# A change to a kernel

A Trainium2 kernel in raw Bass. Each change is traced through the code before it is run; then its result is given, and at the end why.

## The inputs

From the reference program:

~~~python
D_MODEL = 1024
BATCH = 1
SEQ = 512
DEPTH = 2
GRID_W = 64
CTX_LEN = 256
EPS = 1e-6
CONV_DIM = 512
CONV_WIDTH = 31
MLSTM_HEADS = 4
MLSTM_QK = 64
MLSTM_V = 128
MLSTM_CHUNK = 64
AB_SIZES = (CONV_DIM, CONV_DIM, MLSTM_HEADS * MLSTM_QK, MLSTM_HEADS * MLSTM_QK,
            MLSTM_HEADS * MLSTM_V, MLSTM_HEADS * MLSTM_V, 4 * MLSTM_HEADS)
AB_IN = sum(AB_SIZES)
AB_OUT = CONV_DIM + MLSTM_HEADS * MLSTM_V
MLA_HEADS = 16
MLA_Q_LORA = 512
MLA_KV_LORA = 256
MLA_NOPE = 64
MLA_ROPE = 32
MLA_V = 64
MLA_QK = MLA_NOPE + MLA_ROPE
MLA_IN = MLA_Q_LORA + MLA_KV_LORA + MLA_ROPE
ROPE_BASE = 10000.0
ATTN_BLOCK = 128
FFN_DIM = 2816
FFN_CONV_WIDTH = 3
DA_HEADS = 4
DA_HEAD_DIM = 64
DA_V_DIM = 2 * DA_HEAD_DIM
DA_QK = 2 * DA_HEADS * DA_HEAD_DIM
DA_WIDTH = DA_HEADS * DA_V_DIM
DIL_GROUPS = ((128, 1), (512, 4), (2048, 16))
DB_HEADS = 8
DB_HEAD_DIM = 64
DB_WIDTH = DB_HEADS * DB_HEAD_DIM
N_BRANCH = 2
FFN_HIDDEN = -(-8 * D_MODEL // (3 * 256)) * 256
Q_BLOCK = 128
def setup_inputs(seed=0):
    out = dict(first_inputs(seed))
    for name, value in second_inputs(seed + 1).items():
        if name != "x":
            out[name + "_2"] = value
    return out
def setup_inputs(seed=0):
    import zlib
    import numpy as np
    out = dict(_drawn_inputs(seed))
    spreads = {}
    factors = {'ab_ln_b': 4.162,
     'mla_q_norm': 8.0,
     'mla_q_gain': 8.0,
     'mla_k_gain': 8.0,
     'ffn_conv_b': 4.343}
    for name, (base, spread) in spreads.items():
        noise = np.random.default_rng([zlib.crc32(name.encode()), seed]).standard_normal(out[name].shape)
        drawn = base * np.exp(spread * noise) if base else spread * noise
        out[name] = jnp.asarray(drawn.astype(out[name].dtype))
    for name, factor in factors.items():
        out[name] = (out[name] * factor).astype(out[name].dtype)
    return out
~~~

## The kernel

This version passes the check below. Parts that the changes do not touch are left out, as marked.

~~~python
from contextlib import ExitStack
import concourse.bass as bass
import numpy as np
from concourse import mybir
F32 = mybir.dt.float32
F32R = mybir.dt.float32r
ACT = mybir.ActivationFunctionType
ALU = mybir.AluOpType
AX_X = mybir.AxisListType.X
P = 128
D = 1024
KD = D // P
# ... lines 13 to 96 left out
def program(nc, stream, ada, xT, cT, cond, lam, pcol, cmat, trope, brope, bmask, out):
    with ExitStack() as ctx:
# ... lines 99 to 110 left out
        w_raw = sb("w_raw", [P, SLOTS + 1, KD * P])
# ... lines 112 to 472 left out
        of = flat(attP)[:, 2 * T:3 * T]
# ... lines 474 to 696 left out
                    if p == 0:
                        body(Lin(None, 0, 1), copies=call - 2)
                        act_combos_high(act, call)
                        for j in range(2, PLAIN - 1):
                            body(Lin(None, 0, j))
                        body(Lin(None, 0, PLAIN - 1), before_fast=SECTIONS[sec][2])
                        for i in range(2, 4):
                            act_block_high(act, SECTIONS[sec][2], i)
                    act_section(act, sec)
                    if p + 1 < len(PIECES):
                        for m in range(2, KD):
                            act_hi_part(act, g0 + 2 * nj + m)
                        for i in range(4):
                            act_block_high(act, SECTIONS[sec + 1][2], i)
                        continue
                else:
                    items(act, nj - (p == 0), SLOTS, body, j0 + (p == 0))
                if p + 1 < len(PIECES):
                    act_out(act, g0 + 2 * nj)
                elif post is None:
                    act_permute(act, g0 + 2 * nj)
                else:
                    act_out_squares(act, g0 + 2 * nj, 2, post, tile_of(f), n)
        def dve_ffn(dve, call, n, conv, layer, out_body, last_body, last_norm):
            for p, (j0, nj) in enumerate(PIECES):
                g0 = g_piece(call, p)
                if p:
                    dve.wait_ge(chunk_done, done(g0 - 1))
                def body(j, between=None):
                    g = (j - j0) * 2 + g0
                    s = j % SLOTS
                    J = j + call * F_TILES
                    if conv:
                        w = [dcol("ffn_w", j + (layer * 3 + i) * F_TILES) for i in range(3)]
                        dve.wait_ge(*ev(g))
                        cj = cbuf[:, s, 0:n]
                        dve.tensor_scalar(cj, gpad[:, s, 1:1 + n], w[1], dcol("ffn_b", j + layer * F_TILES), ALU.mult, ALU.add
                                          ).then_inc(dve_step, 1)
                        dve.wait_ge(dve_step, v(J * 2 + 1))
                        dve.scalar_tensor_tensor(cj, gpad[:, s, 0:n], w[0], cj, ALU.mult, ALU.add).then_inc(dve_step, 1)
                        dve.wait_ge(dve_step, v(J * 2 + 2))
                        dve.scalar_tensor_tensor(cj, gpad[:, s, 2:2 + n], w[2], cj, ALU.mult, ALU.add).then_inc(conv_ready, 1)
                        dve.wait_ge(gelu_ready, v(J + 1))
                    else:
                        dve.wait_ge(chunk_done, done(g))
                        dve.wait_ge(act_lo, v(J + 1))
                        dve.tensor_tensor(cbuf[:, s, 0:n], bank[g % SLOTS][:, 0:n], rstd, ALU.mult).then_inc(evac[g % SLOTS], 1)
                        if between is not None:
                            between()
                        dve.wait_ge(gelu_ready, v(J + 1))
                    dve.wait_ge(chunk_done, done(g + 1))
                    dve.wait_ge(act_lo, v(J + 1))
                    dve.tensor_tensor(vbuf[:, s, 0:n], bank[(g + 1) % SLOTS][:, 0:n], cbuf[:, s, 0:n], ALU.mult).then_inc(evac[(g + 1) % SLOTS], 1)
                    dve.wait_ge(act_hi, v(J + 1))
                    o = bass.ds(v((j - j0) * T), n)
                    dve.tensor_tensor(b_lo[:, o], vbuf[:, s, 0:n], b_hi[:, o].bitcast(F32), ALU.subtract).then_inc(act_lo, 1)
                if call in FAST:
                    sec = section_no(call, p)
                    if p == 0:
                        first = SECTIONS[sec][2]
                        def beside_last_plain():
                            dve_combos_low(dve, call, 2, 4)
                            dve_block_low(dve, first, 1)
                        body(Lin(None, 0, 0))
                        dve_first_combo(dve, call)
                        body(Lin(None, 0, 1), lambda: dve_more_combos(dve, call))
                        dve_last_combo(dve, call)
                        for j in range(2, PLAIN - 1):
                            body(Lin(None, 0, j))
                        dve_combos_low(dve, call, 0, 2)
                        dve_block_sums(dve, first)
                        body(Lin(None, 0, PLAIN - 1), beside_last_plain)
                        dve_last_sum(dve, first)
                        for i in (2, 3):
                            dve_block_low(dve, first, i)
                    dve_section(dve, sec)
                    if p + 1 < len(PIECES):
                        for m in range(KD):
                            out_body(p, g0 + 2 * nj, Lin(None, 0, m))
                            if m == 4:
# ... lines 777 to 783 stand in the diff
                    items(dve, nj, SLOTS, body, j0)
                if p + 1 == len(PIECES):
                    for m in range(KD):
                        last_body(g0 + 2 * nj, m)
                        if m == 1 and not conv:
                            dve_add_floor(dve, last_norm, call - 2)
                        dve_add_square(dve, last_norm, m, n)
                        if last_norm == "mixpre0":
                            dve_weighed(dve, "mixpre0", "mix_pre", 0, m)
                else:
                    items(dve, KD, SLOTS, lambda m: out_body(p, g0 + 2 * nj, m))
        FAST = (2, 3)
        PLAIN = 4
        SECTIONS, FAST_PAIRS = [], []
        for _call in FAST:
            for _p, (_j0, _nj) in enumerate(PIECES):
                _first = PLAIN if _p == 0 else 0
                SECTIONS.append((_call, _p, len(FAST_PAIRS), _nj - _first))
                FAST_PAIRS += [(_call, _j0 + _j, g_piece(_call, _p) + 2 * _j, len(SECTIONS) - 1) for _j in range(_first, _nj)]
        PRODUCTS = 7
        def section(n):
            sec = FAST_PAIRS[n][3]
            _, _, n0, count = SECTIONS[sec]
            return FAST_PAIRS[n0][2], n0, n0 + count - 1
        def fast_range(sec):
            _, _, n0, count = SECTIONS[sec]
            return FAST_PAIRS[n0][2], FAST_PAIRS[n0][2] + 2 * count
        def chunk_of(n):
            return FAST_PAIRS[n][2]
        def raw_place(n, e):
            g0, n0, _ = section(n)
# ... lines 815 to 821 stand in the diff
            return block_lo, len(BY_POOL) * n + BY_POOL.index(i) + 1
# ... lines 823 to 828 stand in the diff
        h_kept, combo_made, combo_hi, combo_lo = sem("h_kept"), sem("combo_made"), sem("combo_hi"), sem("combo_lo")
        def raw_half(n, e, k):
            return w_raw[:, raw_place(n, e), k * HALF_K:(k + 1) * HALF_K]
        def block_source(n, i):
            return (raw_half(n, 0, 0), pS[:, 0:HALF_K], pS[:, HALF_K:], role_bank(n, 0), raw_half(n, 1, 0),
                    raw_half(n, 0, 1), raw_half(n, 1, 1))[i]
        def block_at(n, i):
            if i == 6:
                return w_hi6[:, :], w_lo6[:, :]
            s, o = (section(n)[0] + i // 2) % SLOTS, i % 2 * HALF_K
            return w_hi[:, s, o:o + HALF_K], w_lo[:, s, o:o + HALF_K]
        kept = [view(8192 + i * HALF_T, HALF_T) for i in range(2)]
        def role_bank(n, role):
            return bank[(fast_range(FAST_PAIRS[n][3])[1] + role) % SLOTS]
        def bank_set(n):
            n0 = section(n)[1]
            return pT[:, (n - n0) % 2 * 512:(n - n0) % 2 * 512 + HALF_T], pO[:, 0:HALF_T], role_bank(n, 1)[:, 0:HALF_T]
        def left_by_plain(n, role):
            g0, _, _ = section(n)
            g1 = fast_range(FAST_PAIRS[n][3])[1]
            return [ev(g) for g in range(g0 - SLOTS, g0) if (g - g1 - role) % SLOTS == 0][0]
        h_copy = [under[:, 2 + i, 2048:4096].rearrange("p (a b) -> p a b", b=T) for i in range(2)]
        combo = [view(4096 + i * 1024, 4, HALF_T) for i in range(4)]
        _places = [xc_t[:, i * 512:(i + 1) * 512] for i in range(4)] + [attP_t[:, i * 512:(i + 1) * 512] for i in range(3)]
        _places += [attT_t[:, i * 512:(i + 1) * 512] for i in range(3)] + [combo_rest[:, :], attA_t[:, 1024:1536], hsum_t[:, 0:512]]
        _places += [arena_t[:, 0:512], arena_t[:, 512:1024], arena_u[:, :]]
        def combo_at(i, half):
            return _places[4 * i + 2 * half], _places[4 * i + 2 * half + 1]
        def moving(i, kt):
            if i in (0, 3, 5):
                row, c0 = {0: (kt, 0), 3: (4 + kt, HALF_T), 5: (4 + kt, 0)}[i]
                return rows(*H, T, row, c0, c0 + HALF_T)
            hi, lo = combo_at({1: 0, 2: 1, 4: 2, 6: 3}[i], kt // 2)
            o = kt % 2 * HALF_T
            return hi[:, o:o + HALF_T], lo[:, o:o + HALF_T]
        def pe_product(pe, n, i):
            call, _, g, _ = FAST_PAIRS[n]
            g0, n0, last_ = section(n)
            pe.wait_ge(*low_made(n, i))
            if i in (1, 2, 4, 6):
                pe.wait_ge(combo_lo, 8 * FAST.index(call) + 2 * {1: 0, 2: 1, 4: 2, 6: 3}[i] + 2)
            place = (0, 1, 0, 1, 0, 2, 0)[i]
            if i == 0 and n - 2 >= n0:
                pe.wait_ge(*ev(chunk_of(n - 2) + 1))
            elif i == 1 and n > n0:
                pe.wait_ge(parts_added, 3 * (n - 1) + 2)
            elif i > 1:
                pe.wait_ge(part_kept, 4 * n + {2: 1, 3: 2, 4: 3, 5: 1, 6: 4}[i])
            dst, (wh, wl) = bank_set(n)[place], block_at(n, i)
            for kt in range(4):
                (hh, hl), o = moving(i, kt), slice(kt * P, (kt + 1) * P)
                begin = kt == 0 and i in (0, 1)
                pe.matmul(dst, wh[:, o], hh, start=begin, stop=False, skip_group_check=True)
                pe.matmul(dst, wh[:, o], hl, start=False, stop=False, skip_group_check=True)
                last = pe.matmul(dst, wl[:, o], hh, start=False, stop=(kt == 3), skip_group_check=True)
            if i == 6:
                last.then_inc(chunk_done, 2)
            else:
                last.then_inc(product_done, 1)
        def act_block_high(act, n, i):
            g0, n0, _ = section(n)
            if i in (0, 6):
                act.wait_ge(landed[raw_place(n, i // 6)], 16 * raw_count(n, i // 6))
            elif i < 5:
                act.wait_ge(sums_made, 4 * n + (0, 3, 4, 4, 2)[i])
            if i == 6:
                if n:
                    act.wait_ge(chunk_done, done(chunk_of(n - 1) + 1))
            elif n == n0:
                act.wait_ge(chunk_done, done(g0 - SLOTS + i // 2))
            else:
                act.wait_ge(product_done, 6 * (n - 1) + i + 1)
            act.activation(block_at(n, i)[0], block_source(n, i), ACT.Copy).then_inc(block_hi, 1)
        def pool_block_low(pool, n, i):
            pool.wait_ge(block_hi, PRODUCTS * n + i + 1)
            hi, lo = block_at(n, i)
            pool.tensor_tensor(lo, block_source(n, i), hi.bitcast(F32), ALU.subtract).then_inc(block_lo, 1)
        def dve_block_low(dve, n, i):
            dve.wait_ge(block_hi, PRODUCTS * n + i + 1)
            hi, lo = block_at(n, i)
            dve.tensor_tensor(lo, block_source(n, i), hi.bitcast(F32), ALU.subtract).then_inc(sum_low, 1)
        def pool_pair_counted(pool, n):
            g = chunk_of(n)
            pool.wait_ge(*low_made(n, 6))
            pool.sem_inc(hi_ready, 2)
            pool.sem_inc(lo_ready, 2)
            for e in range(2):
                pool.sem_inc(raw_full[(g + e) % SLOTS], 16)
        def pool_section(pool, sec):
            _, _, n0, count = SECTIONS[sec]
            for n in range(n0, n0 + count):
                for i in BY_POOL:
                    pool_block_low(pool, n, i)
                    if i == 0 and n > n0:
                        pool_pair_counted(pool, n - 1)
            pool_pair_counted(pool, n0 + count - 1)
        def dve_block_sums(dve, n):
            a = raw_half(n, 0, 0)
            c, d = (raw_half(n, 1, k) for k in range(2))
# ... lines 928 to 934 stand in the diff
            dve.tensor_tensor(block_source(n, 2), block_source(n, 1), a, ALU.subtract).then_inc(sums_made, 1)
        def dve_last_sum(dve, n):
            if n == section(n)[1]:
                dve.wait_ge(*left_by_plain(n, 0))
            dve.wait_ge(sums_made, 4 * n + 3)
            dve.tensor_tensor(block_source(n, 3), raw_half(n, 0, 1), block_source(n, 2), ALU.subtract).then_inc(sums_made, 1)
        def act_h_copy(act, l, k0, k1):
            for kt in range(k0, k1):
                act.activation(h_copy[kt // 4][:, kt % 4, :], x[:, kt, :], ACT.Identity, scale=col("ffn_pre", l * KD + kt)).then_inc(h_kept, 1)
        def dve_first_combo(dve, call):
            c = FAST.index(call)
            low = h_copy[0]
            dve.wait_ge(h_kept, KD * c + 4)
            dve.tensor_tensor(combo[0], low[:, :, HALF_T:T], low[:, :, 0:HALF_T], ALU.subtract).then_inc(combo_made, 1)
        def dve_more_combos(dve, call):
            c = FAST.index(call)
            low, high = h_copy
            left, right = slice(0, HALF_T), slice(HALF_T, T)
            dve.wait_ge(h_kept, KD * c + KD)
            dve.tensor_tensor(combo[2], high[:, :, right], low[:, :, right], ALU.subtract).then_inc(combo_made, 1)
            dve.wait_ge(combo_made, 4 * c + 1)
            dve.tensor_tensor(combo[1], high[:, :, right], combo[0], ALU.subtract).then_inc(combo_made, 1)
        def dve_last_combo(dve, call):
            c = FAST.index(call)
            dve.wait_ge(combo_made, 4 * c + 3)
            dve.tensor_tensor(combo[3], h_copy[1][:, :, 0:HALF_T], combo[1], ALU.subtract).then_inc(combo_made, 1)
        def act_combos_high(act, call):
            c = FAST.index(call)
            for i in range(4):
                act.wait_ge(combo_made, 4 * c + (1, 3, 3, 4)[i])
                for half_ in range(2):
                    src = combo[i][:, 2 * half_:2 * half_ + 2, :].rearrange("p a b -> p (a b)")
                    act.activation(combo_at(i, half_)[0], src, ACT.Copy).then_inc(combo_hi, 1)
        def dve_combos_low(dve, call, i0, i1):
            c = FAST.index(call)
            for i in range(i0, i1):
                for half_ in range(2):
                    src = combo[i][:, 2 * half_:2 * half_ + 2, :].rearrange("p a b -> p (a b)")
                    hi, lo = combo_at(i, half_)
                    dve.wait_ge(combo_hi, 8 * c + 2 * i + half_ + 1)
                    dve.tensor_tensor(lo, src, hi.bitcast(F32), ALU.subtract).then_inc(combo_lo, 1)
        def act_keep(act, n, k):
            n0 = section(n)[1]
            a, d, c = bank_set(n)
            dst = (c, kept[0], kept[1], role_bank(n, 2)[:, 0:HALF_T])[k]
            act.wait_ge(product_done, 6 * n + k + 1 + (k == 3))
            if k == 0:
                act.wait_ge(*(ev(chunk_of(n - 1)) if n > n0 else left_by_plain(n, 1)))
            elif k == 3:
                act.wait_ge(*(ev(chunk_of(n - 1) + 1) if n > n0 else left_by_plain(n, 2)))
            elif n:
                act.wait_ge(parts_added, 3 * (n - 1) + (3 if k == 1 else 1))
            act.activation(dst, d if k == 1 else a, ACT.Copy).then_inc(part_kept, 1)
        def act_fast_silu(act, n):
            call, j, g, _ = FAST_PAIRS[n]
            act.wait_ge(*ev(g))
            cj = cbuf[:, j % SLOTS, :]
            act.activation(cj, cj, ACT.Silu).then_inc(gelu_ready, 1)
        def act_fast_high(act, n):
            call, j, g, _ = FAST_PAIRS[n]
            o = (j - PIECES[SECTIONS[FAST_PAIRS[n][3]][1]][0]) * T
            act.wait_ge(*ev(g + 1))
            act.activation(b_hi[:, o:o + T], vbuf[:, j % SLOTS, :], ACT.Copy).then_inc(act_hi, 1)
        def act_blocks(act, n, at):
            g0, n0, last = section(n - 1)
            if n <= last:
                act_block_high(act, n, at)
                return
            g1 = fast_range(FAST_PAIRS[last][3])[1]
            if at == 2 * ((g1 - g0) % SLOTS) + 1:
                act.wait_ge(product_done, 6 * last + at + 1)
                act_hi_part(act, g1)
        def act_section(act, sec):
            _, _, n0, count = SECTIONS[sec]
            last = n0 + count - 1
            for i in (4, 5):
                act_block_high(act, n0, i)
            for n in range(n0, last + 1):
                act_keep(act, n, 0)
                if n > n0:
                    act_blocks(act, n + 1, 0)
                    act_fast_high(act, n - 1)
                else:
                    act_block_high(act, n0, 6)
                act_keep(act, n, 1)
                if n == n0:
                    act_blocks(act, n + 1, 0)
                act_blocks(act, n + 1, 1)
                act_keep(act, n, 2)
                act_blocks(act, n + 1, 2)
                act_blocks(act, n + 1, 3)
                act_keep(act, n, 3)
                act_blocks(act, n + 1, 4)
                act_blocks(act, n + 1, 5)
                act_fast_silu(act, n)
                if n < last:
                    act_block_high(act, n + 1, 6)
            act_hi_part(act, fast_range(sec)[1] + 1)
            act_fast_high(act, last)
        def dve_right_gate(dve, n):
            call, j, g, _ = FAST_PAIRS[n]
            s, J = j % SLOTS, j + call * F_TILES
            d = bank_set(n)[1]
            dve.wait_ge(product_done, 6 * n + 4)
            dve.wait_ge(part_kept, 4 * n + 3)
            dve.tensor_tensor(d, d, kept[1], ALU.add).then_inc(parts_added, 1)
            dve.wait_ge(act_lo, J + 1)
            dve.wait_ge(parts_added, 3 * n + 1)
            dve.tensor_tensor(cbuf[:, s, HALF_T:T], d, rstd[:, HALF_T:T], ALU.mult).then_inc(parts_added, 1)
        def dve_left_gate(dve, n):
            call, j, g, _ = FAST_PAIRS[n]
            u3 = role_bank(n, 2)[:, 0:HALF_T]
            dve.wait_ge(part_kept, 4 * n + 4)
            dve.tensor_tensor(u3, u3, kept[0], ALU.add).then_inc(parts_added, 1)
            dve.wait_ge(product_done, 6 * n + 6)
            dve.tensor_tensor(cbuf[:, j % SLOTS, 0:HALF_T], bank_set(n)[2], rstd[:, 0:HALF_T], ALU.mult).then_inc(evac[g % SLOTS], 1)
        def dve_fast_value(dve, n):
            call, j, g, _ = FAST_PAIRS[n]
            s, J = j % SLOTS, j + call * F_TILES
            gate, value = cbuf[:, s, :], vbuf[:, s, :]
            dve.wait_ge(gelu_ready, J + 1)
            dve.wait_ge(parts_added, 3 * n + 3)
            dve.tensor_tensor(value[:, HALF_T:T], role_bank(n, 2)[:, 0:HALF_T], gate[:, HALF_T:T], ALU.mult)
            dve.wait_ge(chunk_done, done(g + 1))
            dve.tensor_tensor(value[:, 0:HALF_T], bank_set(n)[0], gate[:, 0:HALF_T], ALU.mult).then_inc(evac[(g + 1) % SLOTS], 1)
        def dve_fast_low(dve, n):
            call, j, g, _ = FAST_PAIRS[n]
            J, o = j + call * F_TILES, (j - PIECES[SECTIONS[FAST_PAIRS[n][3]][1]][0]) * T
            dve.wait_ge(act_hi, J + 1)
            dve.tensor_tensor(b_lo[:, o:o + T], vbuf[:, j % SLOTS, :], b_hi[:, o:o + T].bitcast(F32), ALU.subtract).then_inc(act_lo, 1)
        def dve_section(dve, sec):
            _, _, n0, count = SECTIONS[sec]
            last = n0 + count - 1
# ... lines 1068 to 1073 stand in the diff
                if n > n0:
                    dve_fast_low(dve, n - 1)
                if n < last:
                    dve_block_low(dve, n + 1, 1)
                    dve_block_low(dve, n + 1, 2)
                dve_right_gate(dve, n)
# ... lines 1080 to 1085 stand in the diff
            return FAST.index(call) * len(PIECES) + p
        def plain_runs(g0):
            runs = []
            for sec in range(len(SECTIONS)):
                a, b = fast_range(sec)
                runs.append((g0, a, sec))
                g0 = b
            return runs + [(g0, G_ALL, None)]
        def residual_body(dve, dst, n, layer, stream_):
            def body(p, g0, m):
                dve.wait_ge(chunk_done, done(m + g0))
                xm = dst[:, dyn(m, 1), :].rearrange("p a b -> p (a b)")
                dve.scalar_tensor_tensor(xm, bank[(m + g0) % SLOTS][:, 0:n], modd(layer, 5, m, stream_), xm,
                                         ALU.mult, ALU.add).then_inc(evac[(m + g0) % SLOTS], 1)
            return body
        floor_step = sem("floor_step")
        def act_floor(act, l):
            act.wait_ge(rstd_ready, NORMS.index(f"ffnpre{l}") + 1)
            act.activation(rt, rt, ACT.Exp).then_inc(floor_step, 1)
        def dve_add_floor(dve, name, l):
            total = added_strip(0)
            dve.wait_ge(floor_step, 2 * l + 1)
            dve.wait_ge(sq_ready, N_BASE[NORMS.index(name)] + 1)
            dve.scalar_tensor_tensor(total, rt, D * EPS / P, total, ALU.mult, ALU.add).then_inc(floor_step, 1)
            dve.wait_ge(floor_step, 2 * l + 2)
        def f_body(dve):
            def body(p, g0, m):
                dve.wait_ge(chunk_done, done(m + g0))
                fm = f[:, dyn(m, 1), :].rearrange("p a b -> p (a b)")
                if p == 0:
                    dve.tensor_copy(fm, bank[(m + g0) % SLOTS][:, :]).then_inc(evac[(m + g0) % SLOTS], 1)
                else:
                    dve.tensor_tensor(fm, bank[(m + g0) % SLOTS][:, :], fm, ALU.add).then_inc(evac[(m + g0) % SLOTS], 1)
            return body
        def g_ffn_end(call):
            return G_FFN[call] + FFN_CHUNKS - 1
        def keys(d, t):
            if d == 0:
                return [(0, t + 1)]
            return [(t, 2)] if t < 2 else [(0, 2), (t, 6)]
        def tiles(d, t):
            return [k for a, b in keys(d, t) for k in range(a, b)]
        def queries(d, kt):
            if d == 0:
                return [(kt, 6)]
            return [[(0, 1), (2, 6)], [(0, 6)]][kt] if kt < 2 else [(2, kt + 1)]
        ORDER = ((0, 1, 2, 3, 4, 5), (1, 0, 5, 4, 3, 2))
        def place(d, t):
            return ORDER[d].index(t)
        def gcol(d, t, h):
            return d * 24 + place(d, t) * 4 + h
        def pe_gates(pe, i):
            if i == 1:
                pe.wait_ge(*ev(G_QKVO[0]))
                pe.wait_ge(*ev(G_QKVO[1]))
                pe.wait_ge(tap_done[0], CT * TAPS)
                for d in range(2):
                    r = slice(32 * d, 32 * d + 8)
                    for p, t in enumerate(ORDER[d]):
                        o = d * 512 + p * 8
                        last = pe.matmul(pS[:, o:o + 8], grow[r, t * P:(t + 1) * P], ident[r, r], start=True, stop=True)
                last.then_inc(gate_sums, 1)
            elif i == 3:
                pe.wait_ge(*gate_step("logf_ready"))
                b4 = pS[:, 512:560].rearrange("p (d t h) -> p d t h", d=2, h=HEADS_M)
                f4 = ga.rearrange("p (d t e) -> p d t e", d=2, e=2 * HEADS_M)[:, :, :, HEADS_M:]
                for d in range(2):
                    pe.matmul(b4[:, d], const(("upto", "from")[d]), f4[:, d], start=(d == 0), stop=False)
                for k in range(1, 6):
                    last = pe.matmul(b4[:, :, k:6, :], ones, f4[:, :, 0:6 - k, :], start=False, stop=(k == 5))
                last.then_inc(gate_sums, 1)
            elif i == 5:
                pe.wait_ge(*gate_step("u_ready"))
                pe.matmul(pS[0:24, 0:P], u_[:, 0:24], ident, start=True, stop=True)
                pe.matmul(pS[32:56, 0:P], u_[:, 24:48], const("flip"), start=True, stop=True).then_inc(gate_sums, 1)
            elif i == 7:
                pe.wait_ge(*gate_step("prefix_max", 6))
                pe.matmul(pS[0:1, 512:568], prefix[1][:, 191:192], ident[0:56, 0:56], start=True, stop=True).then_inc(gate_sums, 1)
            elif i == 8:
                pe.wait_ge(*gate_step("carried"))
# ... lines 1166 to 1565 left out
                last = dve.scalar_tensor_tensor(pk, half_of("S", m)[:, a * P:b * P], QK_M ** -0.5, pk, ALU.mult, ALU.mult)
# ... lines 1567 to 2959 left out
        def _(sp):
            for dst, src in ((pc[:, :], pcol), (cm[:, :], cmat), (x[:, :, :], xT), (cond_sb[:, :], cond), (lam_in, lam)):
                sp.dma_start(dst, src).then_inc(consts_in, 16)
            def load(r, s):
                sp.wait_ge(lo_ready, r * SLOTS + (s + 1 - SLOTS))
                sp.dma_start(w_raw[:, s, :], stream[r * SLOTS + s]).then_inc(raw_full[s], 16)
            for g in range(2):
                sp.dma_start(w_raw[:, g, :], stream[g]).then_inc(raw_full[g], 16)
            for k in range(ADA_FIRST):
                sp.dma_start(ada_place(k), ada[k]).then_inc(landed[k], 16)
            sp.dma_start(xc[:, :, :], cT).then_inc(ctx_in, 16)
            sp.dma_start(w_raw[:, 2, :], stream[2]).then_inc(raw_full[2], 16)
            with sp.Fori(1, r_mlstm) as r:
                for s in range(SLOTS):
                    load(r, s)
            sp.wait_ge(chunk_done, done(G_QKVO[0] + 12))
            for s in range(SLOTS):
                sp.dma_start(spare[s], ada[ADA_FIRST + s]).then_inc(ada_in[s], 16)
            sp.wait_ge(chunk_done, done(G_QKVO[1] + 12))
            for j in range(2):
                for src, dst in zip((qm, km), swapped_rows(j)):
                    for r0 in (0, 64):
                        sp.dma_start(dst[64 - r0:P - r0, :], src[r0:r0 + 64, j, :]).then_inc(swapped_in, 16)
            turns = (n_ada - ADA_FIRST) // SLOTS
            with sp.Fori(1, turns) as r:
                for s in range(SLOTS):
                    sp.wait_ge(ada_used, r * SLOTS + (ADA_FIRST + s - SLOTS + 1))
                    sp.dma_start(spare[s], ada[r * SLOTS + (ADA_FIRST + s)]).then_inc(ada_in[s], 16)
            for k in range(ADA_FIRST + turns * SLOTS, n_ada):
                s = (k - ADA_FIRST) % SLOTS
                sp.wait_ge(ada_used, k - SLOTS + 1)
                sp.dma_start(spare[s], ada[k]).then_inc(ada_in[s], 16)
            def load_plain(g, sec=None):
                if sec is None:
                    sp.wait_ge(lo_ready, g - SLOTS + 1)
                else:
                    _, _, n0, count = SECTIONS[sec]
                    n, e = [(n, e) for n in range(n0, n0 + count) for e in range(2) if raw_place(n, e) == g % SLOTS][-1]
                    sp_raw_released(sp, n, e)
                sp.dma_start(w_raw[:, g % SLOTS, :], stream[g]).then_inc(raw_full[g % SLOTS], 16)
            def load_pair(n):
                g0, n0, _ = section(n)
                for e in range(2):
                    k = 2 * (n - n0) + e
                    s = raw_place(n, e)
                    if 0 < k < 4:
                        sp.wait_ge(lo_ready, g0 - SLOTS + k)
                    else:
                        for m, d in [(m, d) for m in range(n) for d in range(2) if raw_place(m, d) == s][-1:]:
                            sp_raw_released(sp, m, d)
                    sp.dma_start(w_raw[:, s, :], stream[chunk_of(n) + e]).then_inc(landed[s], 16)
            before = None
            for a, b, sec in plain_runs(r_mlstm * SLOTS):
# ... lines 3013 to 3019 left out
                if b // SLOTS - a // SLOTS >= 2:
                    with sp.Fori(a // SLOTS, b // SLOTS) as r:
# ... lines 3022 to 3031 left out
            for kt in (0, 1, 4, 2, 3, 5, 7, 6):
                if kt in END_POOL:
                    sp.wait_ge(end_added, END_POOL.index(kt) + 1)
                else:
                    sp.wait_ge(x_ready, (2 * LAYERS - 1) * KD + END_DVE.index(kt) + 1)
                sp.dma_start(out[:, kt, :], x[:, kt, :]).then_inc(stored, 16)
            sp.wait_ge(stored, 16 * KD)
# ... lines 3039 to 3388 left out
~~~

## The check

Each version is built for the chip and then run in the instruction-level simulator with its race detector on. The run must end, and the outputs must be finite and agree with the reference within bounds. A version can fail by a data race, a semaphore race, a deadlock, NaN or inf, wrong values, a read of memory that it has not written, or a refusal by the build. The simulator fills memory that was never written with NaN and refuses most reads of bytes that still belong to an earlier tile. The race detector takes semaphore waits and drains, with what follows from them, as order. Queue order serves between TensorE's matmuls and transposes, except in the row-tile case below; on another engine it does not order a compute instruction's write after an earlier compute instruction's read, whatever the distance. It also counts as data races, when nothing orders them, two engines on one PSUM bank and 32-partition quadrant, reads included; two matmuls from different row tiles of one tiling mode into one bank and quadrant; and two Pool instructions in which different Q7 cores both read or both write the same 16 partitions, the cores being counted from each operand's start partition. A wait on an engine's compute instruction covers its earlier compute instructions. Most reads of SBUF or PSUM bytes last written under another tensor's name are refused, padding included.

## Change 1, to the kernel above

~~~diff
--- before.py
+++ after.py
@@ -777,7 +777,7 @@
                                 dve_block_sums(dve, SECTIONS[sec + 1][2])
                             elif m == 6:
                                 dve_last_sum(dve, SECTIONS[sec + 1][2])
-                                for i in BY_DVE:
+                                for i in BY_DVE[:3]:
                                     dve_block_low(dve, SECTIONS[sec + 1][2], i)
                         continue
                 else:
@@ -815,7 +815,7 @@
             return (SLOTS, g0 % SLOTS, (g0 + 1) % SLOTS, (g0 + 2) % SLOTS)[(2 * (n - n0) + e) % 4]
         def raw_count(n, e):
             return 1 + sum((raw_place(m, d) == raw_place(n, e)) for m in range(n + 1) for d in range(2) if (m, d) <= (n, e))
-        BY_POOL, BY_DVE = (0, 4, 5, 6), (1, 2, 3)
+        BY_POOL, BY_DVE = (0, 5, 6), (1, 2, 3, 4)
         def low_made(n, i):
             if i in BY_DVE:
                 return sum_low, len(BY_DVE) * n + BY_DVE.index(i) + 1
@@ -823,6 +823,8 @@
         def sp_raw_released(sp, n, e):
             sp.wait_ge(sums_made, 4 * n + 4)
             sp.wait_ge(*low_made(n, 5 + e))
+            if e:
+                sp.wait_ge(*low_made(n, 4))
         sum_low = sem("sum_low")
         sums_made, block_hi, block_lo = sem("sums_made"), sem("block_hi"), sem("block_lo")
         product_done, part_kept, parts_added = sem("product_done"), sem("part_kept"), sem("parts_added")
@@ -928,7 +930,7 @@
             for e in range(2):
                 dve.wait_ge(landed[raw_place(n, e)], 16 * raw_count(n, e))
             if n:
-                dve.wait_ge(sum_low, len(BY_DVE) * n)
+                dve.wait_ge(sum_low, len(BY_DVE) * (n - 1) + 3)
             dve.tensor_tensor(block_source(n, 1), c, d, ALU.add).then_inc(sums_made, 1)
             dve.tensor_tensor(c, a, c, ALU.subtract).then_inc(sums_made, 1)
             dve.wait_ge(sums_made, 4 * n + 1)
@@ -1068,6 +1070,8 @@
             for n in range(n0, last + 1):
                 if n > n0:
                     dve_fast_value(dve, n - 1)
+                else:
+                    dve_block_low(dve, n0, 4)
                 if n < last:
                     dve_block_sums(dve, n + 1)
                     dve_last_sum(dve, n + 1)
@@ -1080,6 +1084,8 @@
                 if n < last:
                     dve_block_low(dve, n + 1, 3)
                 dve_left_gate(dve, n)
+                if n < last:
+                    dve_block_low(dve, n + 1, 4)
             dve_fast_value(dve, last)
             dve_fast_low(dve, last)
         def section_no(call, p):
~~~

### Trace

1. Hunks in order.
 - Next section's preparation at `m == 6`: DVE lowers `BY_DVE[:3]`, that is blocks 1, 2, 3.
 - Block 4 moves from `BY_POOL` to `BY_DVE`. `block_lo` now counts 3 per pair and `sum_low` 4.
 - `sp_raw_released` with e = 1 also waits for block 4's low.
 - `dve_block_sums` waits for `sum_low` 4(n-1)+3.
 - `dve_section` lowers block 4 of n0 at its start.
 - It lowers block 4 of n+1 after `dve_left_gate(n)`.

2. Geometry. `raw_place` has four places in `w_raw[:, SLOTS+1]`, so SLOTS is 3. Block 4's source is `raw_half(n,1,0)`. Its hi and lo lie in slot (g0+2)%3, offset 0. All are SBUF from partition 0, so DVE may take both inputs, and the second is still bitcast to F32.

3. Does `sum_low` rise in the order that `low_made` assumes? n = 0: DVE issues block 1 in `beside_last_plain`, then 2 and 3, then 4 at the section start, giving 1, 2, 3, 4. n = 1: blocks 1 and 2 give 5 and 6, block 3 comes before the left gate (7), and block 4 after it (8). For the last pair, block 4 comes in iteration last-1. The next section's first pair gets 1, 2, 3 at `m == 6` and 4 at its start. A one-pair section also gets its fourth. Only DVE increments the semaphore, and in this order, so no threshold can be met by a different increment.

4. Pool: blocks 0, 5, 6 give `block_lo` 3n+1, 3n+2, 3n+3, and `BY_POOL.index` matches. `pool_pair_counted` waits for block 6 only, no longer implying block 4. Can `lo_ready` free a raw slot too soon? `load_pair` with k = 1..3 waits on `lo_ready` at g0-3+k, for plain chunks g0-3 to g0-1. The other pairs, and plain loads given a section, use `sp_raw_released`. There e = 1 waits for block 6 and for `sum_low` 4n+4. The e = 0 half holds blocks 0 and 5, not 4. `load_pair` and `load_plain` look up the last pair and e on the place and pass these to `sp_raw_released`, and place 3 is always e = 0, so the right release is chosen.

5. Does the weaker wait in `dve_block_sums(n)` expose a write? Old value 3n meant all DVE lows of n-1. New 4(n-1)+3 means blocks 1, 2, 3 of n-1, the readers of pS and `role_bank(n,0)`. The omitted block 4 reads `raw_half(n-1,1,0)`. The in-place write `dve.tensor_tensor(c, a, c, ...)` hits `raw_half(n,1,0)`: k = 3 against k = 1, another place. The same place recurs at n+1, behind `landed`, whose DMA waited for the release. The DVE read-then-write order therefore runs through SP, not the queue.

6. New lo writer: may DVE overwrite w_lo while PE reads? `dve_block_low` waits for `block_hi` 7n+5. ACT gave it after `product_done` 6(n-1)+5, or at n0 after `done(g0-1)`. In reverse, PE product 4 waits for `sum_low` 4n+4, and ACT rewrites that hi block only after that product, which covers DVE's read of hi. The following plain chunk's hi goes through `product_done` 6*last+at+1, with at = 5 for slot 2; this is after product 4. Later plain slots rely on waits in `act_hi_part`, whose body is left out.

7. Deadlock at the section start? DVE waits for `block_hi` 7n0+5. ACT enters `act_section` with block 4 first, needing `sums_made` 4n0+2 and chunk g0-1 complete. For p = 0, DVE's last plain body already waited for that chunk. For p = 1 it is the m = 7 output chunk. All `out_body` calls precede the wait, and excluding block 4 at m = 6 avoids asking for it early.

8. Middle trip, n to n+1. DVE's left gate needs `part_kept` 4n+4 and product 5 of n. Product 5 needs `part_kept` 4n+1 and Pool's block 5. DVE then waits for block 4 hi of n+1. ACT issues this after `act_keep(n,3)`, needing product 4 of n. `act_fast_silu(n)` comes later in ACT order but is not needed here, and its `ev(g)` is from the left gate already issued. Product 4 of n has its low from the previous trip. No cycle appears.

9. SP: pair n0+2 with e = 1 waits for `sum_low` 4n0+4, given before `dve_block_sums(n0+1)`; DVE needs pair n0+2 only a trip later. Last trip: `if n < last` skips a nonexistent block, and `dve_fast_value(last)` follows with its waits intact.

10. Riskiest is the DVE read of `raw_half(n,1,0)` against the reload, closed by `sp.wait_ge(*low_made(n, 4))`. Hidden uses of the old counts in omitted lines cannot be checked. The printed lines show ordering, counts and progress consistent, so a pass is forecast.

Verdict before the run: it passes the check (chance of passing: 88 in 100).

### Result

The version passed the check. It also gave the right result on a Trainium2 chip.

## Why change 1 passed

A near version failed with a data race:

~~~text
RaceCondition: Single-core race (core 0)
READ(w_raw) without proper synchronization with prior op WRITE(w_raw) that updates landed0 to 48, but this READ only waited on landed0 >= 32. The prior op is SDMA packets on HWDGE queue of SP (qSPDynamicHW) engines 0,1,2,3,4,5,6,7,8,9,10,11,12,13,14,15 (#379 on engine 0).
Prior Instruction I-204 :  SP DMACopy wait:S[sum_low]>=4 out=[dt.float32@w_raw_set:[[4096, 128], [1, 1024]]] in=[dt.float32@stream_set+41549824:[[1024, 128], [1, 1024]]] queue=qSPDynamicHW mode=Copy oob_is_err=True cce_op=AluOpType.bypass single_packet=False ant_dge_precooked=True  update:S[landed0]+=16
[cut]
~~~

From that version to this one:

~~~diff
--- before.py
+++ after.py
@@ -1071,4 +1071,6 @@
                 if n > n0:
                     dve_fast_value(dve, n - 1)
+                else:
+                    dve_block_low(dve, n0, 4)
                 if n < last:
                     dve_block_sums(dve, n + 1)
@@ -1082,6 +1084,4 @@
                 if n < last:
                     dve_block_low(dve, n + 1, 3)
-                if n == n0:
-                    dve_block_low(dve, n0, 4)
                 dve_left_gate(dve, n)
                 if n < last:
~~~

`low_made` turns block 4 of pair n into `sum_low` 4n+4. This holds if DVE makes the lows in the order 1, 2, 3, 4 within each pair, before any low of the next pair. For the first pair of a section the new `else: dve_block_low(dve, n0, 4)` ensures it. For later pairs the call after `dve_left_gate` does.

The near version lowered block 4 of n0 only after blocks 1, 2 and 3 of n0+1. Its counts for pair 0 ran: blocks 1 to 3 give 3, block 1 of pair 1 gives 4, and block 4 of pair 0 gives 7. SP's `sp.wait_ge(*low_made(n, 4))` is the `S[sum_low]>=4` on I-204, so it passed at pair 1's first low. I-204 then refilled slot 0 of `w_raw` and raised `landed0` to 48.

The reader waited for `landed0 >= 32`, which is 16 * `raw_count(0, 1)`. It is likely DVE's low of block 4, since the message cuts its name. ACT's copy of block 4 is already ordered through `block_hi` 9, which pair 1's first low waits for.

The rule comes from the code's counting: a semaphore carries a count and not the identity of the increment. The message confirms the effect.

The trace in hindsight. The forecast was right. Step 3 decided it: it ran `sum_low` 1 to 8 over two pairs and found block 4 always fourth. Steps 4 and 9 used that count correctly for the reload. Step 10 names only `sp.wait_ge(*low_made(n, 4))` as the closing line; the near version's I-204 carried that wait and still raced, so the line works only with the order of step 3. Step 6 left later plain slots to `act_hi_part`, and step 10 left old counts in omitted lines open. The passing run settles both for the simulator, and the correct chip result shows no harm there.

To carry over. When a block moves to another engine whose one semaphore counts several blocks by position, list that engine's increments in issue order through the first pair of a section, and check that each threshold is reached by the increment it is meant to name.
